# A change to a kernel

A Trainium2 kernel in Tile. Each change is traced through the code before it is run; then its result is given, and at the end why.

## The inputs

From the reference program:

~~~python
D_MODEL = 1024
BATCH = 1
SEQ = 2048
DEPTH = 1
HY_WIDTH = 512
HY_GROUPS = 8
HY_ORDER = 2
HY_EMB = 33
HY_BANDS = (HY_EMB - 1) // 2
HY_FILT_HIDDEN = 64
HY_FAST_DECAY = 0.3
HY_SLOW_DECAY = 1.5
HY_DECAY_TARGET = 1e-2
HY_MAX_DECAY = math.log(HY_DECAY_TARGET) / HY_FAST_DECAY
HY_MIN_DECAY = math.log(HY_DECAY_TARGET) / HY_SLOW_DECAY
HY_COLS = 3 * HY_WIDTH
RW_WIDTH = 512
RW_HEAD = 64
RW_HEADS = RW_WIDTH // RW_HEAD
RW_LORA_W = 64
RW_LORA_A = 64
RW_LORA_G = 128
RW_GN_EPS = 64e-5
RW_SIZES = [RW_WIDTH, RW_WIDTH, RW_WIDTH, RW_LORA_W, RW_LORA_W, RW_LORA_A, RW_LORA_A, RW_LORA_G]
RW_OFFSETS = [sum(RW_SIZES[:i + 1]) for i in range(len(RW_SIZES) - 1)]
RW_COLS = sum(RW_SIZES)
GATE_COLS = 2 * D_MODEL
IN_COLS = HY_COLS + RW_COLS + GATE_COLS
FFN_HIDDEN = ((8 * D_MODEL + 3 * 256 - 1) // (3 * 256)) * 256
DN_ALPHA = (2.0 * DEPTH) ** 0.25
DN_BETA = (8.0 * DEPTH) ** -0.25
LN_EPS = 1e-5
kernel_name = "hyena_rwkv7_gated_hybrid_encoder_layer"
~~~

The reference program's inputs, by name, type and shape:

~~~text
x: float32 [1, 2048, 1024]
w_in: float32 [1, 1024, 5504]
hy_conv_w: float32 [1, 3, 1536]
hy_conv_b: float32 [1, 1536]
hy_filt_w1: float32 [1, 33, 64]
hy_filt_b1: float32 [1, 64]
hy_filt_w2: float32 [1, 64, 64]
hy_filt_b2: float32 [1, 64]
hy_filt_w3: float32 [1, 64, 64]
hy_filt_b3: float32 [1, 64]
hy_filt_w4: float32 [1, 64, 2048]
hy_sin_freq: float32 [1, 3, 64]
hy_skip: float32 [1, 2, 512]
rw_mu: float32 [1, 1920]
rw_w0: float32 [1, 2, 512]
rw_w2: float32 [1, 2, 64, 512]
rw_a0: float32 [1, 2, 512]
rw_a2: float32 [1, 2, 64, 512]
rw_g2: float32 [1, 128, 512]
rw_k_k: float32 [1, 512]
rw_k_a: float32 [1, 512]
rw_r_k: float32 [1, 8, 64]
rw_gn_w: float32 [1, 512]
rw_gn_b: float32 [1, 512]
w_hy_out: float32 [1, 512, 1024]
w_rw_out: float32 [1, 512, 1024]
w_o: float32 [1, 1024, 1024]
ln1_w: float32 [1, 1024]
ln1_b: float32 [1, 1024]
ffn_w_gate: float32 [1, 1024, 2816]
ffn_w_up: float32 [1, 1024, 2816]
ffn_w_down: float32 [1, 2816, 1024]
ln2_w: float32 [1, 1024]
ln2_b: float32 [1, 1024]
~~~

## The kernel

This version passes the check below. Parts that the changes do not touch are left out, as marked.

~~~python
import math
import numpy as np
import concourse.bass as bass
import concourse.tile as tile
from concourse import mybir
F32 = mybir.dt.float32
F32R = mybir.dt.float32r
AF = mybir.ActivationFunctionType
ALU = mybir.AluOpType
PSUM = bass.MemoryType.PSUM
DRAM = bass.MemoryType.DRAM
P = 128
L = 2048
D = 1024
KT = D // P
NB = L // 512
NIN = 43
HT = 4
HP = 4
CH = 64
NCH = L // CH
# ... lines 22 to 26 left out
PB = 512
def fft_consts():
# ... lines 29 to 32 left out
    F = np.zeros((32, 128, 2, 2, 32))
    G = np.zeros((32, 2, 2, 32, 64))
# ... lines 35 to 49 left out
    F = F.reshape(32, 128, 128).transpose(1, 0, 2)
    G = G.reshape(32, 128, 64).transpose(1, 0, 2)
# ... lines 52 to 72 left out
    def bd(a, b):
        m = np.zeros((128, 128))
        m[:64, :64] = a.reshape(64, 64)
        m[64:, 64:] = b.reshape(64, 64)
        return m
    M = np.stack([bd(sp, gen), bd(sA, iA), bd(sB, iB), bd(gen, gen), bd(iA, iA), bd(iB, iB)], 1)
    return F, G, M
def shape_consts():
    f = np.float32
    F, G, M = fft_consts()
    Fz = np.concatenate([F[:64, 0::2], F[:64, 1::2]], 0)
    out = {"c_F": F, "c_Fz": Fz, "c_G": G, "c_M": M, "c_ident": np.eye(128)}
    p = np.arange(128)
    ind8 = np.zeros((128, HP, 8))
    for hp in range(HP):
# ... lines 88 to 93 stand in the diff
    i = np.arange(64)
    row, col = i[:, None], i[None, :]
    mb = [row < col, row < col]
    mk = [row < col, row > 63 - col]
    rb = [row <= col, 63 - row >= col]
    rk = [row <= col, row >= col]
    even = lambda b, k: np.stack([np.concatenate([k[d], b[d]], 0) for d in range(2)], 1)
    odd = lambda b, k: np.stack([np.concatenate([b[d], k[d]], 0) for d in range(2)], 1)
    out["c_maskA"] = np.stack([even(mb, mk), odd(mb, mk)], 1)
    out["c_maskR"] = np.stack([even(rb, rk), odd(rb, rk)], 1)
    t = np.linspace(0.0, 1.0, L, dtype=f)
    w = (f(2.0 * math.pi) * np.arange(L, dtype=f) / f(L)).astype(f)
# ... lines 106 to 112 left out
    out["c_feats"] = np.concatenate([feats[fwd.reshape(-1)].T, feats[bwd.reshape(-1)].T], 0)
    out["c_tcol"] = -np.concatenate([t[fwd].T, t[bwd].T], 0)
# ... lines 115 to 118 left out
    e0[0, 0] = 1
    out["c_e0"] = e0
    return {k: np.ascontiguousarray(v, dtype=f) for k, v in out.items()}
def lay_out(a):
    g = lambda n: np.asarray(a[n])[0]
    def cols(w, kt, n):
        return w.reshape(kt, P, n, P).transpose(2, 1, 0, 3)
    def vec(v):
        return v.reshape(-1, P).T
# ... lines 128 to 133 stand in the diff
        "x": x,
        "w_in": cols(g("w_in"), KT, NIN),
        "conv_w": g("hy_conv_w").reshape(3, 12, P).transpose(2, 1, 0),
        "conv_b": vec(g("hy_conv_b")),
        "fw1": g("hy_filt_w1"), "fw2": g("hy_filt_w2"), "fw3": g("hy_filt_w3"),
        "fb": np.stack([g("hy_filt_b1"), g("hy_filt_b2"), g("hy_filt_b3")], 1),
        "fsf": g("hy_sin_freq").T,
        "fw4": g("hy_filt_w4").reshape(64, 2, 2, 512),
        "skip": g("hy_skip").reshape(1, 2, 512),
        "mu": vec(g("rw_mu")),
# ... lines 144 to 150 stand in the diff
        "fg": cols(g("ffn_w_gate"), KT, NF), "fu": cols(g("ffn_w_up"), KT, NF),
        "fd": g("ffn_w_down").reshape(NF, P, D),
    }
    o = {k: np.ascontiguousarray(v) for k, v in o.items()}
    o.update(shape_consts())
    return o
class Layer:
    def __init__(self, tc, ins, out, dbg=None):
        self.tc, self.nc, self.i, self.out = tc, tc.nc, ins, out
        self.dbg = dbg or {}
    def split(self, hi, lo, src):
        nc = self.nc
        nc.scalar.copy(hi, src)
        nc.vector.tensor_tensor(out=lo, in0=src, in1=hi.bitcast(F32), op=ALU.subtract)
    def mm3(self, ps, ah, al, bh, bl, start, stop):
        mm = self.nc.tensor.matmul
        mm(ps, ah, bh, start=start, stop=False)
        mm(ps, ah, bl, start=False, stop=False)
        mm(ps, al, bh, start=False, stop=stop)
    def load(self, pool, name, shape=None, q=None):
        src = self.i[name]
        t = pool.tile(list(shape or src.shape), F32, name="k_" + name)
        (q or self.nc.sync).dma_start(t, src)
        return t
    def sin_layer(self, pool, dst, src_ps, b, sf):
# ... lines 176 to 179 left out
        nc.vector.tensor_scalar(out=arg, in0=src_ps, scalar1=b, scalar2=sf, op0=ALU.add, op1=ALU.mult)
        magic = 1.5 * 2.0 ** 23
        nc.vector.tensor_scalar(out=kf, in0=arg, scalar1=1.0 / (2 * math.pi), scalar2=magic, op0=ALU.mult, op1=ALU.add)
        nc.vector.tensor_scalar(out=kf, in0=kf, scalar1=magic, scalar2=None, op0=ALU.subtract)
# ... lines 184 to 186 left out
        for c in (c1, c2, c3):
            nc.vector.scalar_tensor_tensor(out=arg, in0=kf, scalar=-c, in1=arg, op0=ALU.mult, op1=ALU.add)
        nc.vector.tensor_scalar(out=arg, in0=arg, scalar1=3.1415925, scalar2=-3.1415925, op0=ALU.min, op1=ALU.max)
        nc.scalar.activation(dst, arg, AF.Sin)
    def build(self):
        tc, nc = self.tc, self.nc
        with tc.tile_pool(name="dr", bufs=1, space=DRAM) as dr, tc.tile_pool(name="keep", bufs=1) as keep:
            T = lambda n, s: dr.tile(s, F32, name=n)
            self.ident = self.load(keep, "c_ident")
            self.H3d = T("H3d", [P, 32, P])
            self.ud = T("ud", [27, P, L])
            self.gated = T("gated", [16, P, L])
            self.ABd = T("ABd", [2, NCH, P, HP, 256])
            self.Vd = T("Vd", [L, 512])
# ... lines 201 to 211 stand in the diff
                    self.project()
                    self.chain()
                self.hyena()
            self.merge()
            self.ffn()
    def filter_mlp(self, s, ps):
        nc, i = self.nc, self.i
        feats = self.load(s, "c_feats")
        w1 = s.tile([66, P], F32, name="w1")
# ... lines 221 to 224 left out
        for w in (w1, w2, w3):
            nc.vector.memset(w, 0.0)
        nc.sync.dma_start(w1[0:33, 0:64], i["fw1"])
        nc.sync.dma_start(w1[33:66, 64:128], i["fw1"])
# ... lines 229 to 236 left out
        for b in range(4):
# ... lines 238 to 245 left out
            hv = h.rearrange("p (a b) -> p a b", a=8)
# ... lines 247 to 279 left out
    def dense(self, jobs, xs, nxt=None):
        nxt = nxt or self.weights(jobs[0][0])
        for n, (ct, blocks) in enumerate(jobs):
            w = nxt
            if n + 1 < len(jobs):
                nxt = self.weights(jobs[n + 1][0])
            for b in blocks:
                yield from self.block(ct, b, *w, xs)
    def project(self):
        tc, nc, i = self.tc, self.nc, self.i
        ur = (24, 25, 26, 16, 17, 18, 19, 12, 20, 13, 21, 14, 22, 15, 23)
        def weave(main, total, side, work):
            done = 0.0
            at = 0.0
            for t in main:
                done += t
                while side is not None and at * total < done * work:
                    d = next(side, None)
                    if d is None:
                        side = None
# ... lines 300 to 304 left out
        with tc.tile_pool(name="xp2", bufs=1) as xp2, tc.manual_schedule(engines={mybir.EngineType.PE}):
# ... lines 306 to 316 left out
            with tc.tile_pool(name="mlp", bufs=1) as s, tc.tile_pool(name="mlpp", bufs=2, space=PSUM) as ps:
# ... lines 318 to 320 left out
            with tc.tile_pool(name="prep", bufs=1) as sp, tc.tile_pool(name="prepp", bufs=1, space=PSUM) as pp:
                self.prep_consts(sp)
                weave(self.dense([(ct, (2, 3)) for ct in ur], xs), 155.0, self.prep(sp, pp, 0), 64.0)
                def rest():
                    for b in (1, 2, 3):
                        yield from self.prep(sp, pp, b)
                cts = [*range(12), *range(27, NIN)]
                weave(self.dense([(ct, (2, 3)) for ct in cts], xs), 285.0, rest(), 192.0)
        self.x1 = xs[1]
    def prep_consts(self, s):
        nc = self.nc
        self.mu = self.load(s, "mu")
        self.om = s.tile([P, 15], F32, name="om")
        self.hm = s.tile([P, 15], F32, name="hm")
        nc.vector.tensor_scalar(out=self.om, in0=self.mu, scalar1=-1.0, scalar2=1.0, op0=ALU.mult, op1=ALU.add)
        nc.vector.tensor_scalar(out=self.hm, in0=self.mu, scalar1=0.5, scalar2=None, op0=ALU.mult)
        self.w0 = self.load(s, "w0")
        self.a0 = self.load(s, "a0")
        for t in (self.w0, self.a0):
            nc.vector.tensor_scalar(out=t, in0=t, scalar1=0.5, scalar2=None, op0=ALU.mult)
        self.w2 = self.load(s, "w2")
        self.a2 = self.load(s, "a2")
        self.k_k = self.load(s, "k_k")
        ka = self.load(s, "k_a")
        self.ka_h = s.tile([P, HP], F32, name="ka_h")
        self.ka_1 = s.tile([P, HP], F32, name="ka_1")
        nc.vector.tensor_scalar(out=self.ka_h, in0=ka, scalar1=0.5, scalar2=None, op0=ALU.mult)
        nc.vector.tensor_scalar(out=self.ka_1, in0=ka, scalar1=-0.5, scalar2=1.0, op0=ALU.mult, op1=ALU.add)
# ... lines 349 to 356 stand in the diff
        nc = self.nc
        u = s.tile([P, PB + 2], F32, name="u", tag="u", bufs=2)
        lo, hi = (1 if b == 0 else 0), (PB + 1 if b == L // PB - 1 else PB + 2)
        if b == 0:
            nc.vector.memset(u[:, 0:1], 0.0)
        if b == L // PB - 1:
            nc.vector.memset(u[:, PB + 1:PB + 2], 0.0)
        nc.sync.dma_start(u[:, lo:hi], self.ud[ct, :, PB * b - 1 + lo:PB * b - 1 + hi])
        o = s.tile([P, PB], F32, name=tag, tag=tag, bufs=bufs)
        c = ct - 12
        t = s.tile([P, PB], F32, name="sh", tag="sh", bufs=1)
        nc.vector.tensor_tensor(out=t, in0=u[:, 0:PB], in1=u[:, 2:PB + 2], op=ALU.add)
        nc.scalar.activation(o, u[:, 1:PB + 1], AF.Copy, scale=self.om[:, c:c + 1])
        nc.vector.scalar_tensor_tensor(out=o, in0=t, scalar=self.hm[:, c:c + 1], in1=o, op0=ALU.mult, op1=ALU.add)
        return o
    def prep(self, s, ps, b):
        nc = self.nc
        NC = PB // CH
        tt, ts, stt, act, mm = (nc.vector.tensor_tensor, nc.vector.tensor_scalar, nc.vector.scalar_tensor_tensor,
                                nc.scalar.activation, nc.tensor.matmul)
        def pt():
            return ps.tile([P, PB], F32, name="pp", tag="pp", bufs=3)
        ks = []
        for hp in range(HP):
            ks.append(self.shifted(s, 16 + hp, b, f"k{hp}"))
        yield 4.5
        ssq = ps.tile([8, PB], F32, name="ssq", tag="ssq", bufs=1)
        for hp in range(HP):
            sq = s.tile([P, PB], F32, name="sq", tag="t1", bufs=1)
            act(sq, ks[hp], AF.Square, scale=self.k_k[:, hp:hp + 1])
            if hp == 1:
                yield 0.5
            mm(ssq, self.ind8[:, hp], sq, start=hp == 0, stop=hp == HP - 1)
        rn = s.tile([8, PB], F32, name="rn", tag="rn")
        act(rn, ssq, AF.Sqrt)
        ts(out=rn, in0=rn, scalar1=1e-12, scalar2=None, op0=ALU.max)
        nc.vector.reciprocal(out=rn, in_=rn)
        wd = self.shifted(s, 24, b, "wd")
        act(wd, wd, AF.Tanh)
        ad = self.shifted(s, 25, b, "ad")
        gd = self.shifted(s, 26, b, "gd")
        act(gd, gd, AF.Tanh, scale=0.5)
        ts(out=gd, in0=gd, scalar1=0.5, scalar2=0.5, op0=ALU.mult, op1=ALU.add)
# ... lines 400 to 412 stand in the diff
            nb = pt()
# ... lines 414 to 424 stand in the diff
            nc.scalar.copy(vt[:, :, :, hp], vp[:, 0:PB].rearrange("p (a b v) -> p a b v", b=2, v=64))
            if hp == HP - 1:
                nc.sync.dma_start(self.Vd[PB * b:PB * b + PB].rearrange("(a p) c -> p a c", p=P),
                                  vt.rearrange("p a b h v -> p a (b h v)"))
            ksum = s.tile([P, PB], F32, name="ksum", tag="ksum", bufs=2)
            for d in range(2):
                rows = slice(64 * d, 64 * d + 64)
                dp = pt()
                mm(dp, self.w2[rows, P * hp:P * hp + P], wd[rows], start=True, stop=True)
                ap = pt()
                mm(ap, self.a2[rows, P * hp:P * hp + P], ad[rows], start=True, stop=True)
                sg = s.tile([P, PB], F32, name="sg", tag="sg", bufs=1)
                act(sg, dp, AF.Tanh, bias=self.w0[:, 4 * d + hp:4 * d + hp + 1], scale=0.5)
                act(sg, sg, AF.Copy, scale=0.5, bias=0.5)
                ta = s.tile([P, PB], F32, name="ta", tag="ta", bufs=1)
                act(ta, ap, AF.Tanh, bias=self.a0[:, 4 * d + hp:4 * d + hp + 1], scale=0.5)
                cs = s.tile([P, PB], F32, name="cs", tag="cs", bufs=1)
                nc.vector.tensor_tensor_scan(out=cs, data0=self.smask, data1=sg, initial=0.0, op0=ALU.mult, op1=ALU.add)
                pc = s.tile([P, NC, 65], F32, name="pc", tag="pc", bufs=1)
                cv = cs.rearrange("p (c t) -> p c t", t=CH)
                if d == 0:
                    nc.vector.memset(pc[:, :, 0:1], 0.0)
                    nc.scalar.copy(pc[:, :, 1:65], cv)
# ... lines 448 to 454 left out
                pi = s.tile([P, NC, 64], F32, name="pi", tag="pi", bufs=1)
                act(pi, pc[:, :, o:o + 64], AF.Exp, scale=CDEC)
                e = 64 if d == 0 else 0
                nc.vector.tensor_copy(self.Dk[:, d, hp, NC * b:NC * b + NC], pe[:, :, e])
                AB = s.tile([P, NC, 4, 64], F32, name="AB", tag="AB", bufs=2)
                ch = lambda t: t.rearrange("p (c t) -> p c t", t=CH)
                back = (lambda v: v) if d == 0 else (lambda v: v[:, :, ::-1])
                tt(out=back(AB[:, :, 0]), in0=ch(kk), in1=pe[:, :, d:d + 64], op=ALU.mult)
                tt(out=AB[:, :, 1], in0=ch(r), in1=pe[:, :, o:o + 64], op=ALU.mult)
                tb = s.tile([P, PB], F32, name="tb", tag="tb", bufs=1)
                stt(out=tb, in0=ta, scalar=1.0, in1=kk, op0=ALU.add, op1=ALU.mult)
                kd = ksum if d == 0 else s.tile([P, PB], F32, name="kd", tag="sg", bufs=1)
                act(kd, ta, AF.Identity, scale=self.ka_h[:, hp:hp + 1], bias=self.ka_1[:, hp:hp + 1])
                tt(out=kd, in0=k, in1=kd, op=ALU.mult)
                stt(out=back(AB[:, :, 2]), in0=ch(tb), scalar=-0.5, in1=pi, op0=ALU.mult, op1=ALU.mult)
                tt(out=AB[:, :, 3], in0=ch(kd), in1=pi, op=ALU.mult)
                if d == 1:
                    tt(out=ksum, in0=ksum, in1=kd, op=ALU.add)
                dst = self.ABd[d, NC * b:NC * b + NC, :, hp].rearrange("c p t -> p c t")
                nc.sync.dma_start(dst[64:128], AB[64:128].rearrange("p c a t -> p c (a t)"))
                nc.sync.dma_start(dst[0:64, :, 0:128], AB[0:64, :, 0:2].rearrange("p c a t -> p c (a t)"))
                nc.sync.dma_start(dst[0:64, :, 128:192], AB[0:64, :, 3])
# ... lines 477 to 483 stand in the diff
        tc, nc, i = self.tc, self.nc, self.i
        mm, tt, ts = nc.tensor.matmul, nc.vector.tensor_tensor, nc.vector.tensor_scalar
        NG = 8
# ... lines 487 to 497 stand in the diff
            Xs = []
            for k in range(2):
                X = s.tile([P, 32, 64], F32, name=f"X{k}")
                nc.gpsimd.memset(X[32:64, :, 0:32], 0.0)
                nc.gpsimd.memset(X[96:128, :, 0:32], 0.0)
                Xs.append(X)
            row = [slice(0, 64), slice(64, 128)]
            opp = [slice(64, 128), slice(0, 64)]
            quads = [(64 * (1 - j) + 32 * k, j, k) for j in range(2) for k in range(2)]
            up = [slice(64, 96), slice(0, 32)]
            dn = [slice(96, 128), slice(32, 64)]
            hv = lambda a: a.rearrange("p (h v) -> p h v", h=HP)
            def place(n):
                d, m = divmod(n, NCH)
                return d, (m if d == 0 else NCH - 1 - m)
            def pg(name, shape):
                return ps.tile(list(shape), F32, name=name, tag="pg", bufs=2)
            grp = {}
            def masked(out, p, m):
                tt(out=out, in0=p, in1=m.unsqueeze(1).broadcast_to([P, HP, 64]), op=ALU.mult)
            def begin(g):
                grp[g] = dict(G=s.tile([P, 2, 32, 64], F32, name="G1", tag="G1", bufs=2), Gr=[None] * NG)
            def gram(g, st):
                d, c = place(g * NG + st)
                AB = s.tile([P, HP, 256], F32, name="ABp", tag="ABp", bufs=2)
                nc.sync.dma_start(AB, self.ABd[d, c])
                Gr = s.tile([P, 2, HP, 64], F32, name="Gr", tag="Gr", bufs=14)
                p = [pg("pG", (P, HP, P)), pg("pG", (P, HP, P))]
                for hp in range(HP):
                    for j in range(2):
                        mm(p[j][:, hp], AB[row[j], hp, 128:256], AB[row[j], hp, 0:128], start=True, stop=True)
                        yield 0.217
                for j in range(2):
                    masked(grp[g]["G"][:, j, HP * st:HP * st + HP], p[j][:, :, 0:64], mA[:, j, d])
                    masked(Gr[:, j], p[j][:, :, 64:128], mR[:, j, d])
                grp[g]["Gr"][st] = Gr
            def invert(g):
                G, X = grp[g]["G"], Xs[g % 2]
                N = s.tile([P, 32, 32], F32, name="N", tag="N", bufs=1)
                W = s.tile([P, 32, 32], F32, name="W", tag="W", bufs=1)
                nc.gpsimd.memset(W, 0.0)
                nc.gpsimd.memset(W.rearrange("p a b -> p (a b)")[:, 0:1024:33], 1.0)
                for r0, j, k in quads:
                    q = slice(r0, r0 + 32)
                    nc.vector.transpose(N[q].rearrange("p s t -> p t s"),
                                        G[q, j, :, 32 * k:32 * k + 32].rearrange("p n t -> p t n"))
                for m in range(31):
                    a, b = m + 1, 31 - m
                    tmp = s.tile([P, 272], F32, name="tmp", tag="tmp", bufs=1)
                    tv = tmp[:, 0:a * b].rearrange("p (a b) -> p a b", a=a)
                    tt(out=tv, in0=W[:, 0:a, m:m + 1].broadcast_to([P, a, b]),
                       in1=N[:, m:m + 1, m + 1:32].broadcast_to([P, a, b]), op=ALU.mult)
                    tt(out=W[:, 0:a, m + 1:32], in0=W[:, 0:a, m + 1:32], in1=tv, op=ALU.add)
                XT = s.tile([P, 32, 32], F32, name="XT", tag="N", bufs=1)
                for r0, j, k in quads:
                    q = slice(r0, r0 + 32)
                    nc.vector.transpose(X[q, :, 32 * k:32 * k + 32].rearrange("p n j -> p j n"),
                                        W[q].rearrange("p i j -> p j i"))
# ... lines 556 to 584 stand in the diff
                AB = s.tile([P, HP, 256], F32, name="AB", tag="AB", bufs=3)
                nc.sync.dma_start(AB, self.ABd[d, c])
                SV = s.tile([P, 2, HP, 64], F32, name="SV", tag="SV", bufs=3)
                for j in range(2):
                    nc.sync.dma_start(SV[row[j], j], hv(self.Vd[64 * c:64 * c + 64, 256 * j:256 * j + 256]))
                ins[n] = AB, SV
            def token_major(n):
                p = pg("pT", (P, HP, P))
                for hp in range(HP):
                    nc.tensor.transpose(p[:, hp], ins[n][0][:, hp, 128:256], self.ident)
                    yield 0.11
                T2s[n] = s.tile([P, HP, P], F32, name="T2", tag="T2", bufs=2)
                nc.scalar.copy(T2s[n], p)
            def step(n):
                d, c = place(n)
                g, st = divmod(n, NG)
                G, Gr, X = grp[g]["G"], grp[g]["Gr"][st], Xs[g % 2]
                if n % NCH == 0:
# ... lines 603 to 605 left out
                AB, SV = ins.pop(n)
# ... lines 607 to 620 left out
                nc.scalar.copy(SV[opp[0], 0], p[opp[0]])
                nc.vector.tensor_copy(SV[opp[1], 1], p[opp[1]])
                yield 0.22
                pd = ps.tile([P, HP, 64], F32, name="pD", tag="pD", bufs=1)
                for hp in range(HP):
                    for j in range(2):
                        mm(pd[row[j], hp], T2[:, hp, row[j]], SV[:, j, hp], start=True, stop=True)
                S1 = s.tile([P, HP, 64], F32, name="S", tag="S", bufs=2)
                tt(out=S1, in0=pd, in1=S, op=ALU.add)
                tt(out=S1, in0=S1, in1=self.Dk[:, d, :, c:c + 1].broadcast_to([P, HP, 64]), op=ALU.mult)
                state[0] = S1
                yield 0.22
                Y = ps.tile([P, HP, 64], F32, name="pY", tag="pY", bufs=1)
                for hp in range(HP):
                    for j in range(2):
                        o = Y[row[j], hp]
                        mm(o, AB[row[j], hp, 64:128], S[row[j], hp], start=True, stop=False)
                        mm(o, Gr[:, j, hp], SV[:, j, hp], start=False, stop=True)
                    if hp == 1:
                        yield 0.1
                if d == 0:
                    ye = s.tile([P, HP, 64], F32, name="ye", tag="ye", bufs=2)
# ... lines 643 to 784 stand in the diff
        with tc.tile_pool(name="hy", bufs=1) as s, tc.tile_pool(name="hyp", bufs=2, space=PSUM) as ps:
            cw = self.load(s, "conv_w")
            cb = self.load(s, "conv_b")
            tcol = self.load(s, "c_tcol")
            e0 = self.load(s, "c_e0")
            def short(ct, o):
                for b in range(NB):
                    u = s.tile([P, 514], F32, name="cu", tag="cu", bufs=2)
                    lo, hi = (1 if b == 0 else 0), (513 if b == NB - 1 else 514)
# ... lines 794 to 797 left out
                    nc.sync.dma_start(u[:, lo:hi], self.ud[ct, :, 512 * b - 1 + lo:512 * b - 1 + hi])
                    ob = o[:, 512 * b:512 * b + 512]
                    nc.scalar.activation(ob, u[:, 1:513], AF.Identity, scale=cw[:, ct, 1:2], bias=cb[:, ct:ct + 1])
                    for j in (0, 2):
                        stt(out=ob, in0=u[:, j:j + 512], scalar=cw[:, ct, j:j + 1], in1=ob, op0=ALU.mult, op1=ALU.add)
# ... lines 803 to 814 left out
            def row(name):
# ... lines 816 to 825 left out
            def turn(U):
                V = s.tile([P, 32, P], F32, name="V", tag="post", bufs=3)
                for q in range(4):
                    sl = slice(32 * q, 32 * q + 32)
# ... lines 830 to 848 left out
                    p = ps.tile([P, 4, P], F32, name="pg", tag="pf")
# ... lines 850 to 868 left out
            def fwd(z):
                U = pre("Uz")
                Uv = U.rearrange("p (q b) c -> p b q c", b=2)
                for q in range(4):
                    for par in range(2):
                        rw = slice(64 * par, 64 * par + 64)
# ... lines 875 to 884 left out
            def product(Vf, Vz):
                Q = pre("Q")
                AB = {}
# ... lines 888 to 895 left out
                def load(q):
                    p = step3(Vf, q)
                    H = s.tile([P, 4, P], F32, name="H", tag="H", bufs=2)
                    nc.scalar.copy(H, p)
                    Hs = s.tile([P, 4, P], F32, name="Hs", tag="Hs", bufs=2)
                    for blk in range(4):
                        a, b = 32 * blk, 32 * (blk ^ 1)
                        nc.sync.dma_start(Hs[b:b + 32], H[a:a + 32])
                    return H, Hs
# ... lines 905 to 928 left out
            with tc.manual_schedule(engines={mybir.EngineType.PE}):
# ... lines 930 to 934 left out
                for c in range(HT):
                    for o in range(2):
                        if o == 0:
                            fill = chainof(turned(x1o, x1), filt(c, 1))
                        elif c + 1 < HT:
                            zn = zt("z")
                            vo = short(c + 1, row("co"))
                            fill = chainof(turned(vo, zn), filt(c + 1, 0))
                        else:
                            fill = iter(())
# ... lines 945 to 961 left out
                                p = ps.tile([P, 8, 64], F32, name="py", tag="po")
# ... lines 963 to 974 left out
    def merge(self):
        tc, nc, i = self.tc, self.nc, self.i
        stt = nc.vector.scalar_tensor_tensor
        with tc.tile_pool(name="mg", bufs=1) as s, tc.tile_pool(name="mgp", bufs=2, space=PSUM) as ps:
            ys = {}
            for n, src in (("h", self.yhd), ("r", self.yrd)):
                for b in range(NB):
                    raw = s.tile([P, 4, 512], F32, name="yraw", tag="yraw", bufs=2)
                    nc.sync.dma_start(raw, src[:, :, 512 * b:512 * b + 512].rearrange("c p t -> p c t"))
                    hi = s.tile([P, 4, 512], F32R, name=f"y{n}h{b}")
                    lo = s.tile([P, 4, 512], F32R, name=f"y{n}l{b}")
                    self.split(hi, lo, raw)
                    ys[n, b] = hi, lo
            for dt in range(8):
                w = {}
                for n, src in (("h", "w_hy"), ("r", "w_rw")):
                    raw = s.tile([P, 4, P], F32, name="wr", tag="wr", bufs=3)
                    nc.sync.dma_start(raw, i[src][dt])
                    hi = s.tile([P, 4, P], F32R, name="wmh", tag="wmh" + n, bufs=2)
                    lo = s.tile([P, 4, P], F32R, name="wml", tag="wml" + n, bufs=2)
# ... lines 995 to 1010 left out
        with tc.tile_pool(name="wo", bufs=1) as s, tc.tile_pool(name="wop", bufs=3, space=PSUM) as ps:
# ... lines 1012 to 1018 left out
            for b in range(NB):
# ... lines 1020 to 1026 left out
                for t in range(4):
                    tk = 4 * b + t
                    tl = slice(P * t, P * t + P)
# ... lines 1030 to 1045 left out
    def norm(self, s, z):
        nc = self.nc
        st = s.tile([P, 2, 6], F32, name="bst", tag="bst", bufs=2)
# ... lines 1049 to 1058 left out
    def ffn(self):
        tc, nc, i = self.tc, self.nc, self.i
        with tc.tile_pool(name="ff", bufs=1) as s, tc.tile_pool(name="ffp", bufs=2, space=PSUM) as ps:
            self.ln_consts(s, "ln2")
            for half in range(2):
                acc = []
                xs = []
                for b in range(2):
                    xh = s.tile([P, KT, 512], F32R, name="fxh", tag=f"fxh{b}")
                    xl = s.tile([P, KT, 512], F32R, name="fxl", tag=f"fxl{b}")
                    for t in range(4):
# ... lines 1070 to 1075 left out
                        for q in range(2):
# ... lines 1077 to 1080 left out
                            hi, lo = (v[:, 4 * q:4 * q + 4, P * t:P * t + P] for v in (xh, xl))
# ... lines 1082 to 1084 left out
                pend = None
                def down(hs):
                    for t in range(8):
                        p = ps.tile([P, 2, 512], F32, name="pd", tag="pd")
                        tl = slice(P * t, P * t + P)
# ... lines 1090 to 1094 left out
                for f in range(NF):
                    w = {}
                    for n in ("fg", "fu", "fd"):
                        raw = s.tile([P, D], F32, name="raw", tag="raw", bufs=3)
                        nc.sync.dma_start(raw, i[n][f].rearrange("p k c -> p (k c)") if n != "fd" else i[n][f])
                        hi = s.tile([P, D], F32R, name="fwh", tag="fwh" + n, bufs=2)
                        lo = s.tile([P, D], F32R, name="fwl", tag="fwl" + n, bufs=2)
# ... lines 1102 to 1105 left out
                    for b in range(2):
                        xh, xl = xs[b]
                        pgt = ps.tile([P, 512], F32, name="pg", tag="pg")
# ... lines 1109 to 1117 left out
                        sl = slice(512 * b, 512 * b + 512)
# ... lines 1119 to 1121 left out
                    pend = hh, hl, w["fd"][0], w["fd"][1]
# ... lines 1123 to 1140 left out
~~~

## The check

Each version is built for the chip and then run in the instruction-level simulator with its race detector on. The run must end, and the outputs must be finite and agree with the reference within bounds. A version can fail by a data race, a semaphore race, a deadlock, NaN or inf, wrong values, a read of memory that it has not written, or a refusal by the build. The simulator fills memory that was never written with NaN and refuses most reads of bytes that still belong to an earlier tile. Tile gives a tile its slot at its first write; tiles of one tag take their slots in the order in which the code first writes them, while other ready work may be reordered; a deadlock over slots is found when the kernel is built. The race detector takes semaphore waits and drains, with what follows from them, as order. Queue order serves between TensorE's matmuls and transposes, except in the row-tile case below; on another engine it does not order a compute instruction's write after an earlier compute instruction's read, whatever the distance. It also counts as data races, when nothing orders them, two engines on one PSUM bank and 32-partition quadrant, reads included; two matmuls from different row tiles of one tiling mode into one bank and quadrant; and two Pool instructions in which different Q7 cores both read or both write the same 16 partitions, the cores being counted from each operand's start partition. A wait on an engine's compute instruction covers its earlier compute instructions. Most reads of SBUF or PSUM bytes last written under another tensor's name are refused, padding included.

## Change 1, to the kernel above

~~~diff
--- before.py
+++ after.py
@@ -88,6 +88,7 @@
         ind8[p, hp, hp * 2 + p // 64] = 1
     out["c_ind8"] = ind8
     out["c_ind8T"] = ind8.transpose(2, 1, 0)
+    out["c_bones"] = (p[:, None] // 64 == p[None, :] // 64)
     sm = np.ones((128, 512))
     sm[:, ::CH] = 0
     out["c_smask"] = sm
@@ -128,6 +129,8 @@
     def heads(v):
         n = v.shape[-1] // 64
         return v.reshape(v.shape[:-1] + (n // 2, 2, 64)).swapaxes(-3, -2).reshape(v.shape)
+    def chan(v):
+        return v.reshape(2, 2, 2, 64).transpose(1, 3, 0, 2).reshape(P, 4)
     x = np.asarray(a["x"])[0]
     o = {
         "xT": x.T.reshape(KT, P, L).transpose(1, 0, 2),
@@ -144,7 +147,7 @@
         "w0": vec(g("rw_w0")), "a0": vec(g("rw_a0")),
         "w2": g("rw_w2").reshape(P, 512), "a2": g("rw_a2").reshape(P, 512), "g2": heads(g("rw_g2")),
         "k_k": vec(g("rw_k_k")), "k_a": vec(g("rw_k_a")), "r_k": vec(g("rw_r_k").reshape(-1)),
-        "gn_w": heads(g("rw_gn_w")).reshape(2, 256), "gn_b": heads(g("rw_gn_b")).reshape(2, 256),
+        "gn_w": chan(g("rw_gn_w")), "gn_b": chan(g("rw_gn_b")),
         "w_hy": cols(g("w_hy_out"), 4, 8), "w_rw": cols(g("w_rw_out").reshape(2, 2, 2, 64, D).swapaxes(1, 2).reshape(512, D), 4, 8),
         "w_o": g("w_o").reshape(KT, P, D).transpose(1, 0, 2),
         "ln1_w": g("ln1_w"), "ln1_b": g("ln1_b"), "ln2_w": g("ln2_w"), "ln2_b": g("ln2_b"),
@@ -201,11 +204,11 @@
             self.gsd = T("gsd", [P, L])
             self.Yd = T("Yd", [NCH, P, 256])
             self.yhd = T("yhd", [HT, P, L])
+            self.bond = T("bond", [HP, P, L])
             self.yrd = T("yrd", [HP, P, L])
             self.mixd = T("mixd", [KT, P, L])
             self.x1d = T("x1d", [L, D])
             self.Dk = keep.tile([P, 2, HP, NCH], F32, name="Dk")
-            self.bns = keep.tile([P, NCH, HP], F32, name="bns")
             with tc.tile_pool(name="xp1", bufs=1) as self.xp1:
                 with tc.tile_pool(name="wp", bufs=1) as self.wp, \
                         tc.tile_pool(name="accp", bufs=2, space=PSUM) as self.accp:
@@ -349,8 +352,7 @@
         self.r_k = self.load(s, "r_k")
         self.ind8 = self.load(s, "c_ind8")
         self.ind8T = self.load(s, "c_ind8T")
-        self.ones = s.tile([P, 1], F32, name="ones")
-        nc.vector.memset(self.ones, 1.0)
+        self.bones = self.load(s, "c_bones")
         self.smask = s.tile([P, PB], F32, name="smask")
         self.nc.sync.dma_start(self.smask, self.i["c_smask"][:, 0:PB])
     def shifted(self, s, ct, b, tag, bufs=1):
@@ -400,13 +402,14 @@
         nc.sync.dma_start(self.gsd[:, PB * b:PB * b + PB], gd)
         yield 5.5
         vt = s.tile([P, PB // P, 2, HP, 64], F32, name="vt", tag="vt", bufs=1)
-        def bonus(hp, kr):
-            bp = ps.tile([P, NC], F32, name="bp", tag="bp", bufs=1)
-            for c in range(NC):
-                for j in range(2):
-                    rw = slice(64 * j, 64 * j + 64)
-                    mm(bp[rw, c:c + 1], kr[rw, CH * c:CH * c + CH], self.ones[rw], start=True, stop=True)
-            nc.scalar.copy(self.bns[:, NC * b:NC * b + NC, hp], bp)
+        def bonus(hp, kr, v):
+            bp = pt()
+            mm(bp, self.bones, kr, start=True, stop=True)
+            bt = s.tile([P, PB], F32, name="bt", tag="t1", bufs=1)
+            tt(out=bt, in0=bp, in1=v, op=ALU.mult)
+            k, h = divmod(hp, 2)
+            for j in range(2):
+                nc.sync.dma_start(self.bond[2 * k + j, 64 * h:64 * h + 64, PB * b:PB * b + PB], bt[64 * j:64 * j + 64])
         pend = None
         for hp in range(HP):
             k = ks[hp]
@@ -414,11 +417,12 @@
             mm(nb, self.ind8T[:, hp], rn, start=True, stop=True)
             kk = s.tile([P, PB], F32, name="kk", tag="kk", bufs=1)
             stt(out=kk, in0=k, scalar=self.k_k[:, hp:hp + 1], in1=nb, op0=ALU.mult, op1=ALU.mult)
-            v = self.shifted(s, 20 + hp, b, "v")
             r = self.shifted(s, 12 + hp, b, "r")
-            yield 2.5
+            yield 1.7
             if pend:
                 bonus(*pend)
+            v = self.shifted(s, 20 + hp, b, "v")
+            yield 1.7
             vp = pt()
             for q in range(PB // P):
                 nc.tensor.transpose(vp[:, P * q:P * q + P], v[:, P * q:P * q + P], self.ident)
@@ -477,7 +481,7 @@
                 nc.sync.dma_start(dst[0:64, :, 192:256], AB[0:64, :, 2])
                 yield 5.0
             stt(out=ksum, in0=r, scalar=self.r_k[:, hp:hp + 1], in1=ksum, op0=ALU.mult, op1=ALU.mult)
-            pend = hp, ksum
+            pend = hp, ksum, v
         yield 1.0
         bonus(*pend)
     def chain(self):
@@ -487,11 +491,8 @@
         with tc.tile_pool(name="ch", bufs=1) as s, tc.tile_pool(name="chp", bufs=1, space=PSUM) as ps:
             mA = self.load(s, "c_maskA")
             mR = self.load(s, "c_maskR")
-            gw = s.tile([P, 256], F32, name="gw")
-            gb = s.tile([P, 256], F32, name="gb")
-            for t, n in ((gw, "gn_w"), (gb, "gn_b")):
-                for j in range(2):
-                    nc.sync.dma_start(t[64 * j:64 * j + 64], i[n][j:j + 1].broadcast_to([64, 256]))
+            gw = self.load(s, "gn_w")
+            gb = self.load(s, "gn_b")
             g2 = self.load(s, "g2")
             eps = s.tile([P, 1], F32, name="eps")
             nc.vector.memset(eps, GN_EPS)
@@ -556,29 +557,25 @@
                     if k == 0:
                         nc.vector.transpose(XT[q].rearrange("p n i -> p i n"), W[q])
                 grp[g]["XT"] = XT
-            def finish(g):
+            def finish(g, hb):
                 G, XT, X = grp[g]["G"], grp[g]["XT"], Xs[g % 2]
-                for hb in range(2):
-                    sl = slice(16 * hb, 16 * hb + 16)
-                    p1 = pg("pW1", (P, 16, 32))
-                    for n in range(16):
-                        for j in range(2):
-                            mm(p1[dn[j], n], G[up[j], j, 16 * hb + n, 32:64], XT[up[j], 16 * hb + n], start=True, stop=True)
-                        yield 0.06
-                    w1 = s.tile([P, 16, 32], F32, name="w1", tag="w1", bufs=2)
-                    nc.scalar.copy(w1[dn[0]], p1[dn[0]])
-                    nc.vector.tensor_copy(w1[dn[1]], p1[dn[1]])
-                    grp[g][hb] = w1
-                for hb in range(2):
-                    sl = slice(16 * hb, 16 * hb + 16)
-                    w1 = grp[g][hb]
-                    p2 = pg("pW2", (P, 16, 32))
-                    for n in range(16):
-                        for j in range(2):
-                            mm(p2[up[j], n], w1[dn[j], n], X[dn[j], 16 * hb + n, 32:64], start=True, stop=True)
-                        yield 0.06
-                    nc.scalar.copy(X[up[0], sl, 32:64], p2[up[0]])
-                    nc.vector.tensor_copy(X[up[1], sl, 32:64], p2[up[1]])
+                sl = slice(16 * hb, 16 * hb + 16)
+                p1 = pg("pW1", (P, 16, 32))
+                for n in range(16):
+                    for j in range(2):
+                        mm(p1[dn[j], n], G[up[j], j, 16 * hb + n, 32:64], XT[up[j], 16 * hb + n], start=True, stop=True)
+                    yield 0.06
+                w1 = s.tile([P, 16, 32], F32, name="w1", tag="w1", bufs=2)
+                nc.scalar.copy(w1[dn[0]], p1[dn[0]])
+                nc.vector.tensor_copy(w1[dn[1]], p1[dn[1]])
+                yield 0.06
+                p2 = pg("pW2", (P, 16, 32))
+                for n in range(16):
+                    for j in range(2):
+                        mm(p2[up[j], n], w1[dn[j], n], X[dn[j], 16 * hb + n, 32:64], start=True, stop=True)
+                    yield 0.06
+                nc.scalar.copy(X[up[0], sl, 32:64], p2[up[0]])
+                nc.vector.tensor_copy(X[up[1], sl, 32:64], p2[up[1]])
             ins, T2s, state = {}, {}, [None]
             def fetch(n):
                 d, c = place(n)
@@ -643,142 +640,145 @@
                     nc.scalar.copy(ye, Y)
                     nc.sync.dma_start(hv(self.Yd[c]), ye)
                 else:
-                    normed(c, Y, SV)
+                    normed(c, Y)
                 yield 0.24
             out, ys = {}, {}
-            def normed(c, Y, SV):
-                bc = lambda a: a.unsqueeze(2).broadcast_to([a.shape[0], HP, 64])
+            def normed(c, Y):
+                act = nc.scalar.activation
                 y = s.tile([P, HP, 64], F32, name="y", tag="ye", bufs=2)
                 nc.sync.dma_start(y, hv(self.Yd[c]))
-                gs = s.tile([P, 64], F32, name="gs", tag="gs", bufs=2)
-                nc.sync.dma_start(gs, self.gsd[:, 64 * c:64 * c + 64])
                 tt(out=y, in0=Y, in1=y, op=ALU.add)
-                st = s.tile([P, HP], F32, name="st", tag="st", bufs=2)
-                nc.vector.tensor_reduce(out=st, in_=y, axis=mybir.AxisListType.X, op=ALU.add)
-                ts(out=st, in0=st, scalar1=1.0 / 64, scalar2=None, op0=ALU.mult)
-                tt(out=y, in0=y, in1=bc(st), op=ALU.subtract)
+                nm = s.tile([P, HP], F32, name="nm", tag="nm", bufs=2)
+                nc.vector.tensor_reduce(out=nm, in_=y, axis=mybir.AxisListType.X, op=ALU.add)
+                ts(out=nm, in0=nm, scalar1=-1.0 / 64, scalar2=None, op0=ALU.mult)
                 sq = s.tile([P, HP, 64], F32, name="sq", tag="sq", bufs=1)
-                nc.scalar.activation(sq, y, AF.Square)
                 vr = s.tile([P, HP], F32, name="vr", tag="vr", bufs=2)
-                nc.vector.tensor_reduce(out=vr, in_=sq, axis=mybir.AxisListType.X, op=ALU.add)
-                nc.scalar.activation(vr, vr, AF.Sqrt, scale=1.0 / 64, bias=eps)
+                for h in range(HP):
+                    act(sq[:, h], y[:, h], AF.Square, bias=nm[:, h:h + 1], accum_out=vr[:, h:h + 1])
+                act(vr, vr, AF.Sqrt, scale=1.0 / 64, bias=eps)
                 nc.vector.reciprocal(out=vr, in_=vr)
-                tt(out=y, in0=y, in1=bc(vr), op=ALU.mult)
-                tt(out=y, in0=y, in1=hv(gw), op=ALU.mult)
-                tt(out=y, in0=y, in1=hv(gb), op=ALU.add)
-                for j in range(2):
-                    tt(out=sq[row[j]], in0=SV[row[j], j], in1=bc(self.bns[row[j], c]), op=ALU.mult)
-                tt(out=y, in0=y, in1=sq, op=ALU.add)
-                ys[c] = y, gs
-            def gated(c):
-                y, gs = ys.pop(c)
-                p = pg("pgg", (P, HP, 64))
-                for j in range(2):
-                    mm(p[row[j]], gs, hv(g2[:, 256 * j:256 * j + 256]), start=True, stop=True)
-                    yield 0.43
-                tt(out=y, in0=p, in1=y, op=ALU.mult)
+                tt(out=nm, in0=nm, in1=vr, op=ALU.mult)
+                for h in range(HP):
+                    act(y[:, h], y[:, h], AF.Identity, scale=vr[:, h:h + 1], bias=nm[:, h:h + 1])
                 ys[c] = y
             def channel_major(c):
-                p = pg("pgt", (P, 2, P))
+                p = pg("pgt", (P, 2, 2, 64))
                 yf = ys.pop(c).rearrange("p h v -> p (h v)")
                 for k in range(2):
-                    nc.tensor.transpose(p[:, k], yf[:, P * k:P * k + P], self.ident)
+                    nc.tensor.transpose(p[:, k].rearrange("p j t -> p (j t)"), yf[:, P * k:P * k + P], self.ident)
                     yield 0.11
                 h = c % 2
                 if h == 1:
-                    out[0] = s.tile([P, 2, 2, 2, 64], F32, name="yo", tag="yo", bufs=2)
-                nc.scalar.copy(out[0][:, :, :, h], p.rearrange("p k (j t) -> p k j t", j=2))
-                if h == 0:
-                    nc.sync.dma_start(self.yrd[:, :, 64 * c:64 * c + 128].rearrange("c p t -> p c t"),
-                                      out[0].rearrange("p k j h t -> p (k j) (h t)"))
+                    out[0] = s.tile([P, 4, 2, 64], F32, name="yo", tag="yo", bufs=2)
+                yo = out[0]
+                for k in range(4):
+                    nc.scalar.activation(yo[:, k, h], p[:, k // 2, k % 2], AF.Identity, scale=gw[:, k:k + 1], bias=gb[:, k:k + 1])
+            def gated(c):
+                tl = slice(64 * c, 64 * c + 128)
+                yo = out[0].rearrange("p k h t -> p k (h t)")
+                gs = s.tile([P, P], F32, name="gs", tag="gs", bufs=1)
+                nc.sync.dma_start(gs, self.gsd[:, tl])
+                bn = s.tile([P, 4, P], F32, name="bn", tag="bn", bufs=1)
+                nc.sync.dma_start(bn, self.bond[:, :, tl].rearrange("c p t -> p c t"))
+                tt(out=yo, in0=yo, in1=bn, op=ALU.add)
+                p = pg("pgg", (P, 4, P))
+                for k in range(4):
+                    mm(p[:, k], g2[:, 256 * (k % 2) + 128 * (k // 2):][:, 0:128], gs, start=True, stop=True)
+                    yield 0.22
+                tt(out=yo, in0=p, in1=yo, op=ALU.mult)
+                nc.sync.dma_start(self.yrd[:, :, tl].rearrange("c p t -> p c t"), yo)
             xs = {1: self.x1}
             def columns():
                 for b in (1, 0):
                     if b == 0:
                         xs[0] = self.load_x(self.xp1, 0, 1)
-                        yield None
+                        yield -22.0
                     yield from self.dense([(ct, (b,)) for ct in (*range(12), *range(27, NIN))], xs)
             more, left = columns(), [5.16 * 56]
-            class Weave:
-                aux, hold = [], 0.0
-                def dense(w, need):
-                    while need > 0 and w.hold <= 0:
-                        t = next(more, 0)
-                        if t == 0:
-                            left[0] = 0
-                            return
+            N = 2 * NCH
+            LAST = N - 4
+            def beside(n, make=True):
+                g, st = divmod(n, NG)
+                parts = []
+                if n + 1 < N:
+                    parts.append((0.44, lambda: token_major(n + 1)))
+                if n > NCH + 2 and n % 2:
+                    parts.append((0.87, lambda: gated(place(n - 2)[1])))
+                if n > NCH:
+                    parts.append((0.22, lambda: channel_major(place(n - 1)[1])))
+                if g + 1 < N // NG:
+                    if st < 2:
+                        parts += [(1.74, lambda k=k: gram(g + 1, k)) for k in range(4 * st, 4 * st + 4)]
+                    if st >= 6:
+                        parts.insert(0, (2.0, lambda: finish(g + 1, st - 6)))
+                return sum(t for t, _ in parts), [f() for _, f in parts] if make else None
+            costs = [beside(n, False)[0] for n in range(N)]
+            def share(n):
+                if n >= LAST:
+                    return 0.0
+                lo, hi = 0.0, 100.0
+                for _ in range(30):
+                    lv = 0.5 * (lo + hi)
+                    if sum(max(lv - x, 2.0) for x in costs[n:LAST]) < left[0]:
+                        lo = lv
+                    else:
+                        hi = lv
+                return max(lo - costs[n], 2.0)
+            hold = [0.0]
+            def main():
+                while True:
+                    t = next(more, None) if hold[0] <= 0 else None
+                    if t is None:
+                        return
+                    if t < 0:
+                        hold[0] = -t
+                        return
+                    left[0] -= t
+                    yield t
+            def fill(need, aux, cost):
+                d, a = main(), 0.0
+                did = 0.0
+                while did < need or a < cost:
+                    t = None
+                    if did < need and (a >= cost or did * cost <= a * need):
+                        t = next(d, None)
                         if t is None:
-                            w.hold = 22.0
-                            return
-                        need -= t
-                        left[0] -= t
-                def side(w, need):
-                    while need > 0 and w.aux:
-                        t = next(w.aux[0], None)
-                        if t is None:
-                            w.aux.pop(0)
+                            did = need
                         else:
-                            need -= t
-            wv = Weave()
-            N = 2 * NCH
+                            did += t
+                        continue
+                    if not aux:
+                        a = cost
+                        continue
+                    t = next(aux[0], None)
+                    if t is None:
+                        aux.pop(0)
+                    else:
+                        a += t
             with tc.manual_schedule(engines={mybir.EngineType.PE}):
                 begin(0)
-                wv.dense(6)
-                for st in range(NG):
-                    for t in gram(0, st):
-                        pass
-                    wv.dense(1.5)
-                invert(0)
                 fetch(0)
                 fetch(1)
-                wv.dense(50)
-                wv.aux = [finish(0), token_major(0)]
-                wv.side(1e9)
-                wv.dense(3)
+                fill(18.0, [gram(0, st) for st in range(NG)], 14.0)
+                invert(0)
+                fill(36.0, [], 0.0)
+                fill(8.0, [token_major(0), finish(0, 0), finish(0, 1)], 1e9)
                 for n in range(N):
                     g, st = divmod(n, NG)
-                    aux = []
-                    cost = 0
-                    if n + 1 < N:
-                        aux.append(token_major(n + 1))
-                        cost += 0.44
-                    if g + 1 < N // NG:
-                        if st == 0:
-                            begin(g + 1)
-                        for k in ((0, 1, 2), (3, 4, 5), (6, 7))[st] if st < 3 else ():
-                            aux.append(gram(g + 1, k))
-                            cost += 1.74
-                        if st == 7:
-                            aux.insert(0, finish(g + 1))
-                            cost += 3.9
-                    if n > NCH:
-                        c = place(n - 1)[1]
-                        aux += [gated(c)]
-                        cost += 0.86
-                    if n > NCH + 1:
-                        c = place(n - 2)[1]
-                        aux.insert(0, channel_major(c))
-                        cost += 0.22
-                    wv.aux = aux
+                    if st == 0 and g + 1 < N // NG:
+                        begin(g + 1)
+                    cost, aux = beside(n)
+                    sh = share(n)
                     if n + 2 < N:
                         fetch(n + 2)
-                    share = left[0] / max(N - 4 - n, 1)
-                    total = share + cost
                     for need in step(n):
-                        wv.dense(share * need)
-                        wv.side(cost * need)
-                        wv.hold -= max(total * need, 2.0)
-                    wv.side(1e9)
-                    if st == 3 and g + 1 < N // NG:
+                        fill(sh * need, aux, cost * need)
+                        hold[0] -= max((sh + cost) * need, 2.0)
+                    fill(0.0, aux, 1e9)
+                    if st == 1 and g + 1 < N // NG:
                         invert(g + 1)
-                for c in (1, 0):
-                    if c == 0:
-                        wv.aux = [gated(0)]
-                        wv.side(1e9)
-                    wv.aux = [channel_major(c)]
-                    wv.side(1e9)
-                wv.hold = 0
-                wv.dense(1e9)
+                hold[0] = 0.0
+                fill(1e9, [channel_major(0), gated(0)], 1e9)
     def hyena(self):
         tc, nc, i = self.tc, self.nc, self.i
         mm, tt, stt = nc.tensor.matmul, nc.vector.tensor_tensor, nc.vector.scalar_tensor_tensor
~~~

### Trace

1. Hunks in order.
   - `c_bones`: new [128,128] constant.
   - `chan`: new layout [128,4] for `gn_w` and `gn_b`.
   - `bond`: new DRAM tile [4,128,2048]. `bns` leaves `keep`.
   - `prep_consts`: `ones` is replaced by `bones`.
   - `bonus`: one matmul into a `pp` slot, a product into tag `t1`, two DMAs to `bond`. Tag `bp` leaves PSUM.
   - `prep`: the load of `v` moves behind `bonus`, one more yield is added, and `pend` carries `v`.
   - `chain`: `gw` and `gb` are loaded as [128,4]. `finish` takes `hb`. `normed`, `channel_major` and `gated` are rewritten. The weave becomes `beside`, `share`, `main` and `fill`; grams come 4+4 at st 0 and 1, `invert` at st 1, `finish` at st 6 and 7.

2. Does `bones` give the old sum? `mm(bp, self.bones, kr)` sums over the 64 partitions of the same head for each token and repeats the sum on them. The old code gave this sum per token at `bns[64j+t, c, hp]`. Multiplied by `v`, which is channel-major for heads 2hp and 2hp+1, it is the same bonus. The boolean matrix becomes f32 in the last line of `shape_consts`, and `load` takes its shape. Every row of `bp` is written.

3. Where does it land? Head 2hp+j, with hp = 2k+h, is 4k+2h+j, stored at `bond[2*k+j, 64*h:...]`. In the chain, `Y` has partition 64j+t and free (hp, v). Transposing columns 128k..128k+127 gives partition 64h+v and free (j, t), and `p[:, k // 2, k % 2]` makes chunk 2k+j. `chan` reshapes to (k,h,j,v) and transposes to (h,v,k,j), so its column is 2k+j too. For hp=3, j=0 both sides say chunk 2, rows 64–127. `w_rw`, unchanged, has the order (k,j,h,v). These agree.

4. Gate weights: `heads(g2)` puts the column at 256j+64hp+v = 256j+128k+64h+v. The slice starts at `256*(k%2)+128*(k//2)`; for chunk 3 that is 384:512, in bounds. The product is [128 channels, 128 tokens] in one 512-byte part of a 2 KiB bank. Each part is a complete group, so clearing the written-bits of the bank harms nothing.

5. `v` has one slot and is now held in `pend`. For hp=1 the order is `bonus(0, ksum, v)` and then the new `shifted(..., "v")`, whose first write waits for the earlier transposes and the product. Neither needs the new tile. The last `bonus` comes before the next `prep` writes `v`. `t1` alternates between `sq` and `bt`; `bt` is freed by its two DMAs, which wait for nothing later. `bp` comes from the three `pp` slots and is freed by the vector product. One PSUM input and one SBUF input are legal there.

6. The added yield changes the total: old 4.5+0.5+5.5+4·12.5+1 = 61.5, new 10.5+4·13.4+1 = 65.1, above the `64.0` passed to `weave`. Is the end of `prep` then dropped? After the printed `side = None`, the five lines up to the `with` are left out. Whether they drain `side` cannot be read. Nothing printed shows a loss, so no fault can be rested on it; it stays an open risk.

7. `normed`: `nm` = −mean. `act(..., AF.Square, bias=nm, accum_out=vr)` gives the sum of (y−mean)². The Trainium skill's ScalarE page has func(scale·in+bias) and an accumulator output along the free dimension. Then vr = 1/sqrt(sum/64+eps), nm·vr = −mean·rstd, and `Identity` gives the normalised y. The four accumulations have separate columns of `vr`. That each starts afresh is what the form implies; the skill does not state the reset. All four columns are written before the Sqrt. `sq` is written and never read, which is harmless.

8. Pair order. At n=33 `channel_major(31)` allocates `yo` and fills half 1. At n=34 c=30 fills half 0. At n=35 `gated(place(33)[1])` = `gated(30)` stands before `channel_major(29)` in the list, and the generators run in turn, so `out[0]` is still the full pair when read. At n=63 `gated(2)` runs, then `channel_major(1)`. The final list runs c=0 and `gated(0)`. Tokens 64c..64c+127 match half h=0 at even c. `y` of step n is read in step n+1; two `ye` slots suffice.

9. `Gr` has 14 slots. At st=1, tiles 1..7 of group g and 0..7 of g+1 make 15. Tile 7 of g+1 needs tile 1 of g released, whose last read is the `Y` matmuls of that same step. `Gr` is first written in `masked`, after the gram's last yield. Before the closing `yield 0.24`, about 0.76·7.4 = 5.6 of auxiliary cost is placed, plus at most 0.217 overshoot per fill. Tile 7 finishes at 7.38, so its mask falls behind `Y`. Were it earlier, `Y` uses tag `pY` and would still be reached, with no auxiliary work left needing `pg`. No cycle shows.

10. Start: `fill(18.0, grams, 14.0)` sees yields of 8·8·0.217 = 13.888, below 14, so the last `next` returns None and the eighth mask is emitted. This precedes `invert(0)`. In `fill(8.0, ..., 1e9)` one dense item goes first, then all of `token_major` and both `finish` halves, then the rest.

11. In steps, `fill(0.0, aux, 1e9)` drains everything before `invert(g+1)` at st=1, so all eight grams of G are there. `finish(g+1,0)` at st=6 and `finish(g+1,1)` at st=7 write X of the other parity before step 8(g+1). Each half reads `w1` only on the rows it copied. XT holds tag `N` from st=1 to st=7, and the next N comes at the following st=1. G of parity g−1 has finished its last step.

12. Could block 0 of the dense columns be lost? `columns` gives −22.0 once; `main` sets `hold` and returns. Of 289 units, 62 are placed first and about 4.8 per step follow, so block 1's 144 end near n=16. The hold then decays by at least 2 per fill. At the end `hold[0] = 0.0` and need 1e9 drain the rest. The tuple from `beside(n, False)` has the cost first, as `costs` uses it.

13. Space. Chain: −2048+64 for `gw` and `gb`, +2048 for `bn`, `gs` 512 either way; `keep` −512. Prep: +512 for `bones`, −32 for `ones`, `keep` −512. Nothing grows. PSUM in prep loses one bank.

14. Weighed: the riskiest new access is `gated` reading `bond` and the pair `yo`. It is closed by the `bond` DMAs in `bonus`, which Tile tracks on a DRAM tile, and by `gated` standing before `channel_major` in `parts`. Remaining doubts are the hidden drain in `weave` and the accumulator reset. The forecast is that the version passes.

Verdict before the run: it passes the check (chance of passing: 85 in 100).

### Result

The version passed the check.

## Why change 1 passed

A near version read memory that it had not written, or went out of bounds:

~~~text
RuntimeError: Attempt to read data for sbuf tensor yo_12277 (id: 1640) accessed memory that's potentially conflicting with
  - AB_5746 (line 463, 
~~~

From that version to this one:

~~~diff
--- before.py
+++ after.py
@@ -703,8 +703,8 @@
                 if n + 1 < N:
                     parts.append((0.44, lambda: token_major(n + 1)))
+                if n > NCH + 2 and n % 2:
+                    parts.append((0.87, lambda: gated(place(n - 2)[1])))
                 if n > NCH:
                     parts.append((0.22, lambda: channel_major(place(n - 1)[1])))
-                if n > NCH + 2 and n % 2:
-                    parts.append((0.87, lambda: gated(place(n - 2)[1])))
                 if g + 1 < N // NG:
                     if st < 2:
~~~

The fragile place is `out[0]`, a Python handle that two generators share. `channel_major(c)` rebinds it to a new `yo` when `h == 1` and fills only half 1; the next even `c` fills half 0. `gated(c)` reads whatever `out[0]` names, both halves.

In this version `beside` appends `gated(place(n - 2)[1])` ahead of `channel_major(place(n - 1)[1])`, and `fill` exhausts `aux[0]` before it pops it. At n = 35, `gated(30)` therefore uses the pair made from chunks 31 and 30, and only then does `channel_major(29)` rebind `out[0]`.

The near version has those entries swapped. At n = 35 `channel_major(29)` allocates a fresh `yo` and writes half 1; `gated(30)` then takes that tile with half 0 unwritten. Its add `tt(out=yo, in0=yo, in1=bn, op=ALU.add)` is the likely refused read: the message names a read of `yo_12277` over bytes of `AB_5746`, but prints no reading instruction. Tile orders accesses to the tile it is given; it cannot know that another was meant.

The deciding rule, that most reads of bytes still belonging to another tile are refused, comes from the check and the message; the wrong binding comes from the code.

The trace in hindsight. The forecast was right. Step 8 decided it: it ran n = 33, 34, 35 and 63 and closed the pair on `gated` standing before `channel_major`, exactly what the near version swaps. Step 14 names that again.

The pass settles, for this check, the `65.1` against `64.0` doubt of step 6 and the accumulator doubt of step 7. It does not show what the chip's accumulator does.

Step 6 left its point open on left-out lines. Step 9's `0.76·7.4` assumes that the yields of `step` sum to 1, though some stand in left-out lines. Its 7.4 and 7.38 also hold only up to n = 25: at n = 33 `channel_major` adds 0.22, and at n = 41 and 49 `gated` and `channel_major` raise the cost to 8.49 and stand before the grams, so tile 7 finishes near 8.48 against about 6.5 placed; the mask still falls behind `Y`.

To carry over. When reordered generators share a handle that one of them rebinds, run the queue by hand over one full pair and check which tile each reader gets and whether every part of it is written.
